# A change to a kernel

A Trainium2 kernel in raw Bass. Each change is traced through the code before it is run; then its result is given, and at the end why.

## The inputs

From the reference program:

~~~python
D_MODEL = 2048
BATCH = 1
SEQ = 256
DEPTH = 1
ATTN_WIDTH = D_MODEL // 2
CONV_WIDTH = D_MODEL - ATTN_WIDTH
D_MIX = ATTN_WIDTH + CONV_WIDTH
DIFF_HEAD_DIM = 64
N_DIFF_HEADS = ATTN_WIDTH // (2 * DIFF_HEAD_DIM)
CONV_KERNEL = 31
Q_BLOCK = 128
PEER_HEADS = 8
PEER_KEYS = 128
N_EXPERTS = PEER_KEYS * PEER_KEYS
PEER_TOPK = 16
PEER_KEY_DIM = 256
PEER_TOK_BLOCK = 64
EPS = 1e-6
IN_COLS = 3 * ATTN_WIDTH + 2 * CONV_WIDTH
kernel_name = "hybrid_diffattn_conformer_peer_block"
_drawn_inputs = setup_inputs
def setup_inputs(seed: int = 0) -> dict:
    key = jax.random.key(seed)
    ks = jax.random.split(key, 24)
    D = D_MODEL
    f32 = jnp.float32
    nrm = lambda k, shape, s: jax.random.normal(k, shape, f32) * s
    gain = lambda k, shape: 1.0 + nrm(k, shape, 0.05)
    return {
        "x": nrm(ks[0], (BATCH, SEQ, D), 1.0),
        "c": nrm(ks[1], (BATCH, D), 1.0),
        "w_ada": nrm(ks[2], (DEPTH, D, 6 * D), 0.2 * D ** -0.5),
        "b_ada": nrm(ks[3], (DEPTH, 6 * D), 0.01),
        "g_pre_mix": gain(ks[4], (DEPTH, D)),
        "g_post_mix": gain(ks[5], (DEPTH, D)),
        "g_pre_ffn": gain(ks[6], (DEPTH, D)),
        "g_post_ffn": gain(ks[7], (DEPTH, D)),
        "w_in": nrm(ks[8], (DEPTH, D, IN_COLS), D ** -0.5),
        "lambda_q1": nrm(ks[9], (DEPTH, DIFF_HEAD_DIM), 0.1),
        "lambda_k1": nrm(ks[10], (DEPTH, DIFF_HEAD_DIM), 0.1),
        "lambda_q2": nrm(ks[11], (DEPTH, DIFF_HEAD_DIM), 0.1),
        "lambda_k2": nrm(ks[12], (DEPTH, DIFF_HEAD_DIM), 0.1),
        "g_subln": gain(ks[13], (DEPTH, 2 * DIFF_HEAD_DIM)),
        "conv_w": nrm(ks[14], (DEPTH, CONV_KERNEL, CONV_WIDTH), CONV_KERNEL ** -0.5),
        "conv_b": nrm(ks[15], (DEPTH, CONV_WIDTH), 0.01),
        "conv_ln_g": gain(ks[16], (DEPTH, CONV_WIDTH)),
        "conv_ln_b": nrm(ks[17], (DEPTH, CONV_WIDTH), 0.01),
        "w_out": nrm(ks[18], (DEPTH, D_MIX, D), D_MIX ** -0.5),
        "peer_wq": nrm(ks[19], (DEPTH, D, PEER_HEADS * PEER_KEY_DIM), D ** -0.5),
        "peer_k1": nrm(ks[20], (DEPTH, PEER_KEYS, PEER_KEY_DIM // 2), (PEER_KEY_DIM // 2) ** -0.5),
        "peer_k2": nrm(ks[21], (DEPTH, PEER_KEYS, PEER_KEY_DIM // 2), (PEER_KEY_DIM // 2) ** -0.5),
        "peer_u": nrm(ks[22], (DEPTH, N_EXPERTS, D), D ** -0.5),
        "peer_v": nrm(ks[23], (DEPTH, N_EXPERTS, D), (PEER_HEADS * PEER_TOPK) ** -0.5),
    }
def setup_inputs(seed=0):
    import zlib
    import numpy as np
    out = dict(_drawn_inputs(seed))
    spreads = {}
    factors = {'g_pre_mix': 3.672,
     'g_post_mix': 4.355,
     'g_post_ffn': 8.0,
     'lambda_q1': 8.0,
     'lambda_k1': 8.0,
     'lambda_k2': 31.777,
     'g_subln': 5.113,
     'conv_b': 8.0,
     'conv_ln_g': 5.733,
     'conv_ln_b': 8.0,
     'lambda_q2': 2.778}
    for name, (base, spread) in spreads.items():
        noise = np.random.default_rng([zlib.crc32(name.encode()), seed]).standard_normal(out[name].shape)
        drawn = base * np.exp(spread * noise) if base else spread * noise
        out[name] = __import__('jax').numpy.asarray(drawn.astype(out[name].dtype))
    for name, factor in factors.items():
        out[name] = (out[name] * factor).astype(out[name].dtype)
    return out
~~~

## The kernel

This version passes the check below. Parts that the changes do not touch are left out, as marked.

~~~python
from contextlib import ExitStack
import math
import concourse.bass as bass
from concourse import mybir
P = 128
D = 2048
T = 256
TD = 192
TS = T - TD
SLICES = P // TS
KC = D // P
HEADS = 8
# ... lines 13 to 15 left out
CONV_CHUNKS = 8
PEER_HEADS = 8
KEYS = 128
# ... lines 19 to 25 left out
RING = 8
UNIT = 1024
UCH = UNIT // P
BLOCKS = D // P
PAIRS = HEADS // 2
QK_BLOCKS = 4
SLOTS = 4
EXPERT_BLOCKS = KEYS
def at(i, step, first):
    return first if i is None else i * step + first
class Phase:
    def __init__(self, before, n, per, plain=()):
# ... lines 38 to 50 left out
PH_UP = Phase(PH_WQ, EXPERT_BLOCKS // 32, 16)
# ... lines 52 to 54 left out
N_A, N_W = 5 * KC, 2 * KC + 6 * PAIRS
W_QKV, W_OUT = KC, KC + 6 * PAIRS
A_GATE, A_FFN = 2 * KC, 3 * KC
MOD_ORDER = list(range(A_GATE))
for p in range(PAIRS):
    MOD_ORDER += [A_GATE + 4 * p, A_GATE + 4 * p + 1] + [A_FFN + p] * (p > 0)
    MOD_ORDER += [A_GATE + 4 * p + 2] + [A_FFN + p] * (p == 0) + [A_GATE + 4 * p + 3]
# ... lines 62 to 67 stand in the diff
B_END = B_UP + EXPERT_BLOCKS
GROUPS = EXPERT_BLOCKS // 4
TOKEN_GROUPS = TD // 4
ROWS = PEER_HEADS * TOPK // SLICES
USE_FIRST, MASK_FIRST, PUT_FIRST = (5, 7, 9, 11, 13, 15), (4, 6, 8, 10, 12, 14), (7, 9, 11, 13, 15, 15)
USE, MASK, PUT = (1, 4, 6, 9, 12, 14), (0, 3, 5, 8, 11, 13), (3, 6, 8, 11, 14, 15)
# ... lines 74 to 87 left out
AXX = mybir.AxisListType.X
def build_block(nc, x, c, c_row, w_ada, w_gate_f, b_cols, g_cols, rows, w_front, lambdas, g_subln, conv_w,
                conv_vecs, peer_wq, peer_keys, peer_u, u_rows, peer_v, out):
    with ExitStack() as ctx:
        def sb(name, shape, dt=F32):
# ... lines 93 to 99 stand in the diff
        def region(start, *shape):
            n = int(math.prod(shape))
            v = big[:, start:start + n]
            if len(shape) == 2:
                v = v.rearrange("p (a b) -> p a b", b=shape[1])
# ... lines 105 to 113 left out
        upad = region(10240, CONV_CHUNKS, T + PAD)
        mix_junk = region(10240, D)
        convT = region(12528, CONV_CHUNKS, T)
        sig = region(14576, CONV_CHUNKS, T)
        conv_sq = region(14576, CONV_CHUNKS, T)
        yT = region(16624, HEADS, T)
# ... lines 120 to 127 left out
        conv_wt = region(24944, CONV_CHUNKS, TAPS)
        conv_v = region(25192, 3, CONV_CHUNKS)
# ... lines 130 to 134 left out
        keysT = region(30080, 2, KEYS)
# ... lines 136 to 138 left out
        s_all = region(12288, 16, 2 * KEYS)
# ... lines 140 to 145 left out
        st = region(rt, 2, KEYS)
        st2 = region(rt + 256, 2, KEYS)
# ... lines 148 to 160 left out
        ix16 = sb("ix16", [P, 2, TOPK], U32)
        pos16 = sb("pos16", [P, 3, TOPK], U32)
        with nc.sbuf_tensor("raw", [P, RING, UNIT], F32) as raw:
            pass
        w_low = sb("w_low", [P, RING, UNIT], F32R)
        with nc.sbuf_tensor("early", [P, 5 * D], F32) as early:
            pass
        a2 = sb("a2", [P, KC * 2 * T], F32R)
        w_hi = sb("w_hi", [P, 2, UNIT], F32R)
        a_pair = a2[:, :].rearrange("p (k m t) -> p k m t", m=2, t=T)
        a_hi, a_lo = a_pair[:, :, 0, :], a_pair[:, :, 1, :]
        gel_first_in = early[:, 0:KC * 2 * T].rearrange("p (q t) -> p q t", t=T)[:, KC:KC + 12, TD:T]
        a_down = a2[:, 0:8 * 2 * TD].rearrange("p (b c) -> p b c", c=2 * TD)
        acc_gate = early[:, 4 * D:5 * D]
        pairs = [raw[:, 2 * n:2 * n + 2, :].rearrange("p a b -> p (a b)") for n in range(RING // 2)]
        mod_slots = pairs
        w_slots = [early[:, n * D:(n + 1) * D] for n in range(4)]
        got = [region(24576 + n * D, D) for n in range(2)] + [early[:, 3072 + n * D:3072 + (n + 1) * D] for n in range(2)]
        ones = sb("ones", [P, P])
        ident = sb("ident", [P, P])
        iota = sb("iota", [P, P])
        cT = sb("cT", [P, KC])
        b_col = sb("b_col", [P, 4, KC])
        g_col = sb("g_col", [P, 2, KC])
        macc = sb("macc", [P, 4, KC])
        modc = sb("modc", [P, 4, KC])
        gsub = sb("gsub", [P, 1])
        x_st = sb("x_st", [P, 2])
        o_st = sb("o_st", [P, 4])
        m_ss, m_st = sb("m_ss", [P, 2, 4]), sb("m_st", [P, 2])
        x2_ss, x2_st = sb("x2_ss", [P, 2, 2]), sb("x2_st", [P, 2])
        f_ss, f_st = sb("f_ss", [P, 2, 4]), sb("f_st", [P, 2])
        sel_T = sb("sel_T", [P, 3, TD])
        stage = sb("stage", [P, 4, TD])
        oh = sb("oh", [P, 8 * P])
        masks = oh[:, :].rearrange("p (a t k) -> p a t k", a=2, k=P)
        gel_in = (oh[:, 0:4 * TD].rearrange("p (a t) -> p a t", t=TD), stage[:, :, :])
        row_ix = sb("row_ix", [P, ROWS], U32)
        row_gate, dots, row_act = sb("row_gate", [P, ROWS]), sb("dots", [P, ROWS]), sb("row_act", [P, ROWS])
        dots_now = sb("dots_now", [P, N_ROUTE_FIRST, 2])
        pair = sel_T[:, 0, :]
        low = sb("low", [P, TD], F32R)
        ident_r = sb("ident_r", [P, P], F32R)
        tiny = sb("tiny", [P, 32])
# ... lines 205 to 208 left out
        ps = ctx.enter_context(nc.psum_tensor("ps", [P, 8, 512], F32))
        x_saved = nc.dram_tensor("x_saved", (P, 2 * D), F32, kind="Internal").ap()
        gate_saved = nc.dram_tensor("gate_saved", (1, D), F32, kind="Internal").ap()
        gel_saved = nc.dram_tensor("gel_saved", (GROUPS, P, 4 * TD), F32, kind="Internal").ap()
        landed = [sem(f"landed{j}") for j in range(RING // 2)]
        mod_first = [sem(f"mod_first{j}") for j in range(SLOTS)]
        mod_in = [sem(f"mod_in{j}") for j in range(SLOTS)]
        w_in = [sem(f"w_in{j}") for j in range(SLOTS)]
        mod_used, w_used = sem("mod_used"), sem("w_used")
# ... lines 218 to 236 left out
        on_ready, oT_ready, y_ready = sem("on_ready"), sem("oT_ready"), sem("y_ready")
        lam_dots, lam_e = sem("lam_dots"), sem("lam_e")
        chan_sum = sem("chan_sum")
        ln_sum, ln_mean, ln_cent, ln_sq, ln_var, ln_root, ln_n, z_ready = (
            sem("ln_sum"), sem("ln_mean"), sem("ln_cent"), sem("ln_sq"), sem("ln_var"), sem("ln_root"),
# ... lines 242 to 247 stand in the diff
        turned, mod_f, h_hi, h_ready = sem("turned"), sem("mod_f"), sem("h_hi"), sem("h_ready")
        h_put = sem("h_put")
        x2_saved, x2_back = sem("x2_saved"), sem("x2_back")
        gate_f_sum, gate_f_made, gate_f_saved, gate_f_back = (sem("gate_f_sum"), sem("gate_f_made"),
                                                              sem("gate_f_saved"), sem("gate_f_back"))
# ... lines 253 to 271 left out
        at_hi, at_lo = sem("at_hi"), sem("at_lo")
        f_sq, f_gated, f_var, f_root, out_ready, out_done = (sem("f_sq"), sem("f_gated"), sem("f_var"),
                                                             sem("f_root"), sem("out_ready"), sem("out_done"))
        N_SMALL, N_LATE = 4, 4
        block = ctx.enter_context(nc.Block())
        def mod_arrived(n):
# ... lines 278 to 283 stand in the diff
        def _(sp):
            def bring(ph, i, w, block0=0, after=None):
                for n in range(ph.blocks):
                    block = ph.block + n
                    if block < RING // 2 and i is None:
                        sp.wait_ge(mod_used, N_A - SLOTS + block + 1)
                    else:
                        sp.wait_ge(split_used, at(i, ph.per, 2 * block - RING + 2))
                    src = w[block0 + n] if i is None else \
                        w[bass.ds(i * ph.blocks + block0 + n, 1)].rearrange("o p n -> (o p) n")
                    sp.dma_start(pairs[block % 4], src).then_inc(landed[block % 4], 16)
# ... lines 295 to 297 left out
            sp.dma_start(c_line, c_row.partition_broadcast(1)).then_inc(line_in, 16)
            for tt in range(2):
                sp.dma_start(x_tok[:, tt, :], x[tt]).then_inc(x_in, 16)
            def w_load(n):
                if n >= SLOTS:
                    sp.wait_ge(w_used, n - SLOTS + 1)
                sp.dma_start(w_slots[n % SLOTS], w_front[n]).then_inc(w_in[n % SLOTS], 16)
            for n in range(A_GATE):
                if n >= SLOTS:
                    sp.wait_ge(mod_used, n - SLOTS + 1)
                sp.dma_start(mod_slots[n % SLOTS], w_ada[n]).then_inc(mod_first[n % SLOTS], 16)
                if n % 2:
                    w_load(n // 2)
            for n in range(KC, N_W):
                w_load(n)
            def gel_group(g, i):
                src = gel_saved[g] if i is None else gel_saved[bass.ds(i * 2 + g, 1)].rearrange("o p n -> (o p) n")
                sp.dma_start(gel_in[g % 2].rearrange("p a t -> p (a t)"), src).then_inc(gel_back[g % 2], 16)
            def gel_first(j, i):
                if j == 7:
                    for half in range(2):
                        sp.wait_ge(gel_out[half], 16 * GROUPS)
                    gel_group(1, None)
                if j == 11:
                    sp.wait_ge(oh_used, TOKEN_GROUPS)
                    gel_group(2, None)
            def gel_next(j, i):
                if j in (3, 11):
                    g = 1 + j // 8
                    sp.wait_ge(at_made, at(i, 2, g - 1))
                    gel_group(g, i)
            def gel_last(j, i):
                if j == 3:
                    sp.wait_ge(at_made, GROUPS - 2)
                    gel_group(GROUPS - 1, None)
                if j == 7:
                    sp.wait_ge(at_lo, GROUPS // 2)
                    sp.dma_start(x_tok.rearrange("p a b -> p (a b)"), x_saved).then_inc(x2_back, 16)
                    sp.dma_start(gate_f, gate_saved[0, :].partition_broadcast(P)).then_inc(gate_f_back, 16)
            def gate_loads(j, i):
# ... lines 338 to 344 stand in the diff
            def gate_last(j, i):
                gate_loads(PH_WQ.s_end + j, None)
            for it in range(PH_WQ.n):
                bring(PH_WQ, it or None, peer_wq, 0, gate_loads)
            for ph, w, block0 in ((PH_UP, peer_u, 0), (PH_MID, peer_u, EXPERT_BLOCKS // 4),
                                  (PH_ROUTE, peer_u, EXPERT_BLOCKS // 2)):
                bring(ph, None, w, block0, gate_last if ph is PH_UP else None)
                with sp.Fori(1, ph.n) as i:
                    bring(ph, i, w, block0)
            for half in range(2):
                sp.wait_ge(gel_out[half], 16)
            sp.dma_start(gel_first_in, gel_saved[0].rearrange("p (q t) -> p q t", t=TS)).then_inc(gel_back[0], 16)
            bring(PH_DOWN, None, peer_v, 0, gel_first)
            with sp.Fori(1, PH_DOWN.n - 1) as i:
                bring(PH_DOWN, i, peer_v, 0, gel_next)
            bring(PH_DOWN, PH_DOWN.n - 1, peer_v, 0, gel_last)
            for n in range(4):
                tt, half = n // 2, slice((n % 2) * UNIT, (n % 2 + 1) * UNIT)
                sp.wait_ge(out_ready, n + 1)
                sp.dma_start(out[tt * P:(tt + 1) * P, half], ff_tok[:, tt, half]).then_inc(out_done, 16)
            sp.wait_ge(out_done, 64)
        @block.gpsimd
        def _(gp):
            gp.memset(ones[:, :], 1.0).then_inc(consts, 1)
            gp.memset(ident[:, :], 0.0).then_inc(pool, 1)
            gp.wait_ge(pool, 1)
            gp.affine_select(out=ident[:, :], in_=ident[:, :], compare_op=ALU.not_equal, fill=1.0, base=0,
                             pattern=[[-1, P]], channel_multiplier=1).then_inc(consts, 1)
            gp.iota(iota[:, :], pattern=[[1, P]], base=0, channel_multiplier=0,
                    allow_small_or_imprecise_dtypes=True).then_inc(consts, 1)
            gp.iota(distm[:, 0:128], pattern=[[-1, 128]], base=0, channel_multiplier=1,
                    allow_small_or_imprecise_dtypes=True).then_inc(pool, 1)
            gp.iota(distm[:, 128:384], pattern=[[-1, 256]], base=128, channel_multiplier=1,
                    allow_small_or_imprecise_dtypes=True).then_inc(pool, 1)
            gp.wait_ge(pool, 3)
            gp.affine_select(out=distm[:, 0:128], in_=distm[:, 0:128], compare_op=ALU.is_ge, fill=FAR, base=0,
                             pattern=[[-1, 128]], channel_multiplier=1).then_inc(consts, 1)
            gp.affine_select(out=distm[:, 128:384], in_=distm[:, 128:384], compare_op=ALU.is_ge, fill=FAR,
                             base=128, pattern=[[-1, 256]], channel_multiplier=1).then_inc(consts, 1)
            gp.memset(upad[:, :, 0:PAD], 0.0).then_inc(consts, 1)
            gp.memset(acc_gate, 0.0).then_inc(pool, 1)
            gp.wait_ge(pool, 4)
            gp.dma_start(acc_gate[0:1, :], rows[0:1, :]).then_inc(bias_in, 16)
# ... lines 388 to 394 stand in the diff
            def gather(n, table, where, done):
                gp.indirect_dma_start(where, None, table, bass.IndirectOffsetOnAxis(ap=row_ix[:, n:n + 1], axis=0))\
                    .then_inc(done, 16)
            v_rows = peer_v.rearrange("b p d -> (b p) d")
            gp.wait_ge(gate_f_saved, 16)
            gp.wait_ge(row_ix_in, 32)
            for n in range(ROWS):
                if n >= 2:
                    gp.wait_ge(row_used, n - 1)
                gather(n, u_rows, got[n % 2], row_in[n % 2])
            for n in range(ROWS):
                if n < 2:
                    gp.wait_ge(row_used, ROWS - 1 + n)
                elif n < 4:
                    gp.wait_ge(split_used, PH_DOWN.s)
                    gp.wait_ge(at_made, 1)
                else:
                    gp.wait_ge(v_row_used, n - 3)
                gather(n, v_rows, got[n % 4], v_row_in[n % 4])
        @block.scalar
        def _(act):
# ... lines 416 to 436 left out
            for b in range(8):
                act.wait_ge(xn_ready, b + 1)
                act.activation(hT[:, 2 * b:2 * b + 2, :].rearrange("p a b -> p (a b)"), ps[:, b, :], ACT.Copy)\
# ... lines 440 to 445 left out
            for ch in range(CONV_CHUNKS):
                if ch < 6:
                    act.wait_ge(glu_done, ch // 2 + 1)
                else:
                    act.wait_ge(w_used, KC)
                act.activation(sig[:, ch, :], ps[:, 4 + ch // 2, (ch % 2) * T:(ch % 2 + 1) * T], ACT.Sigmoid)\
                    .then_inc(sig_ready, 1)
            def put_qk(p, j):
                e = QK_BLOCKS * p + j
                act.wait_ge(w_used, W_QKV + 6 * p + j + 1)
                if p >= 2:
                    act.wait_ge(s_ready, 2 * p - 2)
                act.activation(qk[:, QK_BLOCKS * (p % 2) + j, :], ps[:, e % 2, 0:T], ACT.Copy).then_inc(qk_evac, 1)
            def put_v(p):
                act.wait_ge(w_used, W_QKV + 6 * p + 6)
                if p >= 2:
                    act.wait_ge(o_ready, 2 * p - 2)
                act.activation(v_tok[:, p % 2, :, :].rearrange("p a b -> p (a b)"), ps[:, 4, :], ACT.Copy)\
                    .then_inc(v_evac, 1)
            def exps(h):
                act.wait_ge(neg_max, h + 1)
                for m in range(2):
                    for qb, (a, b) in enumerate(((0, 128), (128, 384))):
# ... lines 469 to 472 left out
            def put_aT(h):
# ... lines 474 to 476 left out
                act.activation(aT[:, h % 2, :], ps[:, 6, 0:384], ACT.Copy).then_inc(aT_copied, 1)
# ... lines 478 to 486 left out
            def head_norm(p):
# ... lines 488 to 490 left out
                for col in range(4):
                    done = act.activation(o_n[:, col // 2, (col % 2) * P:(col % 2 + 1) * P],
                                          ps[:, 7, col * P:(col + 1) * P], ACT.Copy, scale=o_st[:, col:col + 1])
                done.then_inc(on_ready, 1)
            def put_y(p):
                act.wait_ge(oT_ready, p + 1)
                act.activation(yT[:, 2 * p:2 * p + 2, :].rearrange("p a b -> p (a b)"), ps[:, 6, :], ACT.Copy,
                               scale=gsub[:, 0:1]).then_inc(y_ready, 1)
            act.dma_start(g_row, rows[2, :].partition_broadcast(P)).then_inc(g_row_in, 16)
            for p in range(PAIRS):
# ... lines 501 to 523 left out
            act.activation(conv_sq, convT, ACT.Square).then_inc(ln_sq, 1)
            head_squares(HEADS - 2)
            put_aT(HEADS - 1)
            act.wait_ge(ln_var, 1)
            act.activation(stat[:, 1, :], stat[:, 1, :], ACT.Sqrt).then_inc(ln_root, 1)
            for ch in range(CONV_CHUNKS):
                act.wait_ge(ln_n, 1 + ch // 4)
                act.activation(convT[:, ch, :], convT[:, ch, :], ACT.Silu, bias=conv_v[:, 2, ch:ch + 1],
                               scale=conv_v[:, 1, ch:ch + 1]).then_inc(z_ready, 1)
            head_squares(HEADS - 1)
            head_norm(PAIRS - 1)
            put_y(PAIRS - 1)
            act.wait_ge(gate_made, 4)
            act.dma_start(g_row, rows[3, :].partition_broadcast(P)).then_inc(g_row_in, 16)
            def mix_square(half, n):
                col = 2 * half + n % 2
                act.activation(mix_junk[:, n * 512:(n + 1) * 512], ps[:, (MIX_FIRST, MIX_SECOND)[half][n], :], ACT.Square,
                               accum_out=m_ss[:, n // 2, col:col + 1]).then_inc(mix_sq, 1)
            def mix_squares_first():
                act.wait_ge(w_used, W_OUT + 8)
                for k, n in enumerate((2, 3, 0, 1)):
# ... lines 545 to 547 left out
            def mix_squares_tile(tt):
                act.wait_ge(mix_sq, 4 + 2 * tt)
                if tt:
                    act.wait_ge(w_used, N_W)
# ... lines 552 to 560 left out
            def hi(ph, j, i):
# ... lines 562 to 564 left out
                if j % 2 == 0:
                    act.wait_ge(landed[s // 2 % 4], at(i, 16 * ph.blocks // 4, 16 * (s // 8 + 1)))
                if h >= 2 or i is not None:
                    act.wait_ge(hi_used, ph.count(j, i, 2))
                    act.wait_ge(lo_ready, ph.count(j, i, 2))
# ... lines 570 to 576 stand in the diff
                if n >= 2:
                    act.wait_ge(x2_sq, n - 1)
                act.activation(mix_junk[:, (n % 2) * UNIT:(n % 2 + 1) * UNIT], x_tok[:, n // 2, (n % 2) * UNIT:(n % 2 + 1) * UNIT], ACT.Square,
                               accum_out=x2_ss[:, n // 2, n % 2:n % 2 + 1]).then_inc(x2_sq, 1)
            def x2_sqrt(tt):
# ... lines 582 to 596 left out
            act.wait_ge(w_used, N_W)
# ... lines 598 to 601 left out
            def high_chunk(k):
# ... lines 603 to 606 left out
                act.activation(a_hi[:, k, :], h_full[:, k, :], ACT.Copy).then_inc(h_hi, 1)
# ... lines 608 to 612 left out
            def put_q(blk):
                bank = (MIX_SECOND + MIX_FIRST)[blk // 2]
                act.activation(qT[:, blk, :], ps[:, bank, (blk % 2) * T:(blk % 2 + 1) * T], ACT.Copy)\
                    .then_inc(gemm_evac, 1)
            def copy_scores(k):
                n = (0, 1, 4, 5, 2, 3, 6, 7)[k]
                act.wait_ge(sc_ready, k + 1)
                act.activation(s_all[:, 2 * n:2 * n + 2, :],
                               ps[:, MIX_SECOND[k % 4], :].rearrange("p (a b) -> p a b", a=2), ACT.Copy)\
                    .then_inc(sc_copied, 1)
            act.activation(ident_r[:, :], ident[:, :], ACT.Copy).then_inc(ident_put, 1)
# ... lines 624 to 638 left out
            def put_low(b0, i, per):
                act.wait_ge(split_used, at(i, 2 * per, 2 * b0 + 2))
                act.activation(low[:, :], ps[:, b0 % 2, TD:2 * TD], ACT.Copy).then_inc(low_put, 1)
            def gelu(b0, i, per):
                b = b0 - B_UP
                act.wait_ge(summed, at(i, per, b + 1))
                if b % 2 == 0 and (b >= 4 or i is not None):
                    act.wait_ge(gel_out[b // 2 % 2], at(i, 4 * per, 16 * (b // 4)))
                act.activation(stage[:, b % 4, :], ps[:, b0 % 2, 0:TD], ACT.Gelu).then_inc(gemm_evac, 1)
            def save_pair(b, i, per):
                act.wait_ge(gemm_evac, at(i, per, B_UP + b + 1))
                half = b // 2 % 2
                cols = slice(half * 2 * TD, (half + 1) * 2 * TD)
                dst = gel_saved[b // 4, :, cols] if i is None else \
                    gel_saved[bass.ds(i * (per // 4) + b // 4, 1), :, cols].rearrange("o p n -> (o p) n")
                act.dma_start(dst, stage[:, 2 * half:2 * half + 2, :].rearrange("p a t -> p (a t)"))\
                    .then_inc(gel_out[half], 16)
            def put_weights(g, i):
                act.wait_ge(oh_used, at(i, 6, g + 1))
                act.activation(routed_by_token[:, bass.ds(at(i, 24, 4 * g), 4), :],
                               ps[:, 2 + g % 6, :].rearrange("p (a b) -> p a b", a=4), ACT.Copy).then_inc(w_evac, 1)
# ... lines 660 to 674 left out
            for j in range(PH_UP.per):
# ... lines 676 to 680 left out
                if j == 6:
                    for n in range(2):
                        act.activation(h_twice[:, :, n * TS:(n + 1) * TS], h_full[:, :, TD:T], ACT.Copy)\
# ... lines 684 to 687 left out
                if j == 14:
                    for g in range(4):
                        act.wait_ge(h_turned, g + 1)
                        act.activation(h_tok[:, g * 512:(g + 1) * 512], ps[:, 4 + g, :], ACT.Copy)\
# ... lines 692 to 725 left out
            def high_group(g, i, made):
                act.wait_ge(at_made, made)
                b = 4 * (g % 2)
                act.activation(a_down[:, b:b + 4, P:P + TD], routed_v[:, bass.ds(at(i, 8, 4 * g), 4), :], ACT.Copy)\
                    .then_inc(at_hi, 1)
            def down(i, last=False):
                for j in range(PH_DOWN.per):
                    if i is not None or j >= 2:
# ... lines 734 to 751 left out
            def put_second(b):
                act.wait_ge(split_used, PH_DOWN.s_end - 1 + b // 6)
                act.activation(f_second[:, (b - 4) * 512:(b - 3) * 512], ps[:, b, :], ACT.Copy).then_inc(f_put_act, 1)
# ... lines 755 to 778 left out
        def _(pe):
            def add_low(b, i, per):
                pe.wait_ge(low_put, at(i, per, b - B_UP + 1))
                pe.matmul(ps[:, b % 2, 0:TD], ident_r[:, :], low[:, :], start=False, stop=True,
                          skip_group_check=True).then_inc(summed, 1)
            def product(ph, n, i, ahead=None):
# ... lines 785 to 789 left out
                for half in range(2):
# ... lines 791 to 795 left out
                    if j in ph.plain:
                        for k in range(UCH):
                            kc = half * UCH + k
                            done = pe.matmul(ps[:, b % 2, 0:TD], raw[:, s % RING, k * P:(k + 1) * P],
                                             h_full[:, kc, 0:TD], start=False, stop=False, skip_group_check=True)
# ... lines 801 to 803 left out
                    for k in range(UCH):
                        kc = half * UCH + k
                        done = pe.matmul(ps[:, b % 2, 0:2 * TD].rearrange("p (m t) -> p m t", m=2),
                                         w_hi[:, ph.nth(j) % 2, k * P:(k + 1) * P], a_pair[:, kc, :, 0:TD], start=kc == 0,
                                         stop=False, skip_group_check=True)
                    done.then_inc(hi_used, 1)
                    pe.wait_ge(lo_ready, ph.count(j, i))
                    for k in range(UCH):
                        kc = half * UCH + k
                        done = pe.matmul(ps[:, b % 2, 0:TD], w_low[:, s % RING, k * P:(k + 1) * P], a_hi[:, kc, 0:TD],
                                         start=False, stop=False, skip_group_check=True)
# ... lines 815 to 830 left out
            for k in range(KC):
                n = k
                pe.wait_ge(*w_arrived(n))
                pe.wait_ge(h_made_first, k + 1)
                for ch in range(CONV_CHUNKS):
                    for b in (ch, 8 + ch):
                        done = pe.matmul(ps[:, b // 2, (b % 2) * T:(b % 2 + 1) * T],
                                         w_slots[n % SLOTS][:, b * P:(b + 1) * P], hT[:, k, :],
                                         start=k == 0 and b % 2 == 0, stop=k == KC - 1, skip_group_check=True)
                    if k == KC - 1 and ch in (1, 3, 5):
                        done.then_inc(glu_done, 1)
                done.then_inc(w_used, 1)
            def qk_block(p, j):
# ... lines 844 to 848 left out
                pe.wait_ge(*w_arrived(n))
                for kc in range(KC):
                    done = pe.matmul(ps[:, e % 2, 0:T], w_slots[n % SLOTS][:, kc * P:(kc + 1) * P], hT[:, kc, :],
                                     start=kc == 0, stop=kc == KC - 1)
                done.then_inc(w_used, 1)
            def v_half(p, half):
                n = W_QKV + 6 * p + 4 + half
                pe.wait_ge(*w_arrived(n))
                for k in range(KC // 2):
                    kc = half * (KC // 2) + k
                    for tt in range(2):
                        done = pe.matmul(ps[:, 4, tt * T:(tt + 1) * T], hT[:, kc, tt * P:(tt + 1) * P],
                                         w_slots[n % SLOTS][:, k * T:(k + 1) * T],
                                         start=kc == 0 and tt == 0, stop=kc == KC - 1, skip_group_check=True)
                done.then_inc(w_used, 1)
            def scores(h):
# ... lines 865 to 867 left out
                place = QK_BLOCKS * (h // 2 % 2) + h % 2
                q, k = qk[:, place, :], qk[:, place + 2, :]
# ... lines 870 to 874 left out
            def turn_probs(h):
# ... lines 876 to 878 left out
                if h % 2 == 0 and h:
                    pe.wait_ge(y_ready, h // 2)
# ... lines 881 to 884 left out
            def values(h):
                p, cols = h // 2, slice((h % 2) * P, (h % 2 + 1) * P)
# ... lines 887 to 893 left out
                pe.matmul(ps[:, 7, first], aT[:, h % 2, 0:128], v_tok[:, p % 2, 0, cols], start=True, stop=True)
                pe.matmul(ps[:, 7, second], aT[:, h % 2, 128:256], v_tok[:, p % 2, 0, cols], start=True, stop=False)
                pe.matmul(ps[:, 7, second], aT[:, h % 2, 256:384], v_tok[:, p % 2, 1, cols], start=False,
# ... lines 897 to 903 left out
            for p in range(PAIRS):
# ... lines 905 to 917 left out
                else:
                    pe.wait_ge(glu_ready, CONV_CHUNKS)
# ... lines 920 to 928 left out
            def mixed(place):
                if 6 <= place < 14:
                    return convT[:, place - 6, :]
                return yT[:, place if place < 6 else place - 8, :]
            def mix_step(half, j, banks=range(4)):
                n = W_OUT + 8 * half + j
                pe.wait_ge(*w_arrived(n))
                for k in range(2):
                    place = 2 * j + k
                    if 6 <= place < 14:
                        pe.wait_ge(z_ready, place - 5)
                    else:
                        pe.wait_ge(y_ready, j + 1 if j < 3 else PAIRS)
                    for bank in banks:
                        tt, cols = bank // 2, k * UNIT + (bank % 2) * 512
                        done = pe.matmul(ps[:, (MIX_FIRST, MIX_SECOND)[half][bank], :],
                                         mixed(place)[:, tt * P:(tt + 1) * P], w_slots[n % SLOTS][:, cols:cols + 512],
                                         start=place == 0, stop=place == KC - 1, skip_group_check=True)
                if 3 in banks:
                    done.then_inc(w_used, 1)
                elif j == 7:
                    done.then_inc(mix_first, 1)
            pe.wait_ge(qk_evac, QK_BLOCKS * PAIRS)
            pe.wait_ge(v_evac, PAIRS)
            mix_step(0, 0)
# ... lines 954 to 956 left out
            mix_step(0, 1)
# ... lines 958 to 960 left out
            mix_step(0, 2)
            values(HEADS - 1)
            mix_step(0, 3)
            mix_step(0, 4)
            turn_heads(PAIRS - 1)
            mix_step(0, 5)
            mix_step(0, 6)
            pe.wait_ge(mod_used, MOD_GATES)
            pe.wait_ge(ln_var, 1)
            pe.wait_ge(y_ready, PAIRS)
            for g in range(4):
                done = pe.matmul(ps[:, MIX_SECOND[g], :], ones[:, :], acc_gate[:, g * 512:(g + 1) * 512],
                                 start=True, stop=True)
# ... lines 974 to 984 stand in the diff
            def turn_x2(k, tt):
                return pe.matmul(turned_chunk(k)[:, tt * P:(tt + 1) * P], x_tok[:, tt, k * P:(k + 1) * P],
                                 diag[:, tt, :], start=True, stop=True)
            def query_blocks(u):
                k, banks = u % KC, (MIX_SECOND, MIX_FIRST)[u // KC]
                def part(blk, w, a, m):
                    return pe.matmul(ps[:, banks[blk // 2], (blk % 2) * T:(blk % 2 + 1) * T],
                                     w[:, blk * P:(blk + 1) * P], a[:, k, :],
                                     start=k == 0 and m == 0 and blk % 2 == 0, stop=k == KC - 1 and m == 2,
                                     skip_group_check=True)
                pe.wait_ge(hi_ready, u + 1)
                for blk in range(8):
                    part(blk, w_hi[:, u % 2], a_hi, 0)
                    done = part(blk, w_hi[:, u % 2], a_lo, 1)
                done.then_inc(hi_used, 1)
                pe.wait_ge(lo_ready, u + 1)
                for blk in range(8):
                    done = part(blk, w_low[:, u % RING], a_hi, 2)
# ... lines 1003 to 1022 left out
            def expert_scores(k):
                n = (0, 1, 4, 5, 2, 3, 6, 7)[k]
                for j in range(4):
                    r, half = 2 * n + j // 2, j % 2
                    tt, h = 1 - r // 8, r % 8
                    done = pe.matmul(ps[:, MIX_SECOND[k % 4], j * KEYS:(j + 1) * KEYS],
# ... lines 1029 to 1069 left out
            def weights(g, i):
                pe.wait_ge(oh_ready, at(i, 6, g + 1))
                if i is not None:
# ... lines 1073 to 1077 left out
            def turn_choice():
                pe.wait_ge(sel_ready, 1)
                for n, src in enumerate((idx1, idx2, gates)):
                    flat = src.rearrange("p r k -> p (r k)")
# ... lines 1082 to 1100 left out
            def down(i):
                for j in range(PH_DOWN.per):
# ... lines 1103 to 1107 left out
                    high, lower = w_hi[:, j % 2], w_low[:, j % RING]
                    for m, (tt, a, w) in enumerate(((0, first, high), (0, low, high), (1, second, high),
                                                    (0, first, lower), (1, second, lower))):
# ... lines 1111 to 1113 left out
                        for n in range(2):
                            done = pe.matmul(ps[:, 4 * tt + 2 * (j % 2) + n, :], a, w[:, n * 512:(n + 1) * 512],
                                             start=i is None and blk == 0 and m in (0, 2), stop=False,
                                             skip_group_check=True)
# ... lines 1118 to 1126 left out
            for g in range(4):
                cols = slice(g * 512, (g + 1) * 512)
# ... lines 1129 to 1132 left out
                pe.matmul(ps[:, 4 + g, :], pair[:, 0:P], acc[:, cols], start=True, stop=False, skip_group_check=True)
                pe.matmul(ps[:, 4 + g, :], pair[:, TS:TD], f_second[:, cols], start=False, stop=True,
                          skip_group_check=True).then_inc(f_paired, 1)
        @block.vector
        def _(dve):
# ... lines 1138 to 1144 left out
            def make_masks(g, i):
                if i is not None or g:
# ... lines 1147 to 1155 left out
            def lo(ph, j, i):
                where = MASK if i is not None else MASK_FIRST
                if ph is PH_ROUTE and j in where:
                    make_masks(where.index(j), i)
                s, h = ph.s + j, ph.nth(j)
                if j not in ph.plain:
                    dve.wait_ge(hi_ready, ph.count(j, i))
                    dve.tensor_tensor(w_low[:, s % RING, :], raw[:, s % RING, :], w_hi[:, h % 2, :].bitcast(F32),
                                      ALU.subtract).then_inc(lo_ready, 1)
# ... lines 1165 to 1168 left out
            def dots_at(j, i, halves, row0, per):
# ... lines 1170 to 1172 left out
                first = (0 if row0 == ROW_MID else ROW_ROUTE_FIRST) if i is None else row0 - per
                buf, cols = (first + n) % 2, slice(half * UNIT, (half + 1) * UNIT)
                if half == 0:
                    dve.wait_ge(row_in[buf], at(i, 16 * per // 2, 16 * ((first + n) // 2 + 1)))
                if n == 0 and half == 0:
                    if i is not None or row0 != ROW_MID:
# ... lines 1179 to 1182 left out
                d = dve.tensor_tensor_reduce(got[buf][:, cols], got[buf][:, cols], h_tok[:, cols], 1.0, 0.0, ALU.mult,
# ... lines 1184 to 1191 left out
            def gate_f_step(n):
                g, half = n // 2, slice((n % 2) * UNIT, (n % 2 + 1) * UNIT)
# ... lines 1194 to 1200 left out
            def column_sum(nth):
                n, group, k = MOD_AT[nth], (nth // A_FFN) * 2 + nth % 2, (nth % A_FFN) // 2
                dve.wait_ge(*mod_arrived(n))
                dve.tensor_tensor_reduce(mod_slots[n % SLOTS], mod_slots[n % SLOTS], c_all, 1.0, 0.0, ALU.mult, ALU.add,
                                         macc[:, group, k:k + 1]).then_inc(mod_used, 1)
            def gate_step(k):
# ... lines 1207 to 1213 left out
                dve.scalar_tensor_tensor(acc_gate, mod_slots[n % SLOTS], cT[:, k:k + 1], acc_gate, ALU.mult, ALU.add)\
                    .then_inc(mod_used, 1)
            def column_sums(a, b):
                for nth in range(a, b):
                    column_sum(A_FFN + nth)
# ... lines 1219 to 1245 left out
            def conv_taps(a, b):
                for step in range(a, b):
                    ch, j = 2 * (step // (2 * TAPS)) + step % 2, step % (2 * TAPS) // 2
                    if j == 0:
                        dve.tensor_scalar(convT[:, ch, :], upad[:, ch, 0:T], conv_wt[:, ch, 0:1],
                                          conv_v[:, 0, ch:ch + 1], ALU.mult, ALU.add).then_inc(tap, 1)
                    else:
                        dve.wait_ge(tap, step - 1)
                        dve.scalar_tensor_tensor(convT[:, ch, :], upad[:, ch, j:j + T], conv_wt[:, ch, j:j + 1],
                                                 convT[:, ch, :], ALU.mult, ALU.add).then_inc(tap, 1)
            s_read_m = (s_first, s_read)
            def head_scores(h):
# ... lines 1258 to 1263 left out
                for m in range(2):
                    dve.wait_ge(s_read_m[m], h + 1)
                    for qb, (a, b) in enumerate(((0, 128), (128, 384))):
# ... lines 1267 to 1270 left out
            def head_combine(h):
# ... lines 1272 to 1275 left out
                for qb, (a, b) in enumerate(((0, 128), (128, 384))):
                    done = dve.tensor_scalar(p[:, 1, a:b], p[:, 1, a:b], r[:, 2 + qb:3 + qb], None, ALU.mult)
                link(done)
                for qb, (a, b) in enumerate(((0, 128), (128, 384))):
# ... lines 1280 to 1288 left out
            def sum_channels(src):
                dve.tensor_reduce(stat[:, 1, :], src.rearrange("p c t -> p t c"), AXX, ALU.add).then_inc(chan_sum, 1)
            for ch in range(CONV_CHUNKS):
# ... lines 1292 to 1294 left out
            dve.wait_ge(glu_ready, CONV_CHUNKS)
# ... lines 1296 to 1302 left out
            column_sums(0, 1)
# ... lines 1304 to 1306 left out
            link(dve.tensor_tensor(neg_lam, lam_exp[:, 1:2], lam_exp[:, 0:1], ALU.subtract))
            link(dve.tensor_scalar(neg_lam, neg_lam, -LAMBDA_INIT, None, ALU.add))
            for p in range(1, PAIRS):
# ... lines 1310 to 1317 left out
                column_sums(p, p + 1)
# ... lines 1319 to 1328 left out
            dve.wait_ge(tap, TAPS * CONV_CHUNKS)
            sum_channels(convT)
            column_sums(4, 5)
            dve.wait_ge(ln_sum, 1)
            dve.tensor_scalar(stat[:, 0, :], ps[:, 2, 0:T], 1.0 / (P * CONV_CHUNKS), None, ALU.mult)\
                .then_inc(ln_mean, 1)
            dve.wait_ge(ln_mean, 1)
            dve.tensor_tensor(convT, convT, bcast_t(stat[:, 0, :], 8), ALU.subtract).then_inc(ln_cent, 1)
# ... lines 1337 to 1339 left out
            column_sums(5, 7)
            dve.wait_ge(ln_sum, 2)
            dve.tensor_scalar(stat[:, 1, :], ps[:, 3, 0:T], 1.0 / (P * CONV_CHUNKS), EPS, ALU.mult, ALU.add)\
                .then_inc(ln_var, 1)
            column_sums(7, 8)
            dve.wait_ge(ln_root, 1)
            link(dve.reciprocal(stat[:, 1, :], stat[:, 1, :]))
            dve.wait_ge(ln_cent, 1)
            for half in range(2):
                chans = convT[:, 4 * half:4 * half + 4, :]
                dve.tensor_tensor(chans, chans, bcast_t(stat[:, 1, :], 4), ALU.mult).then_inc(ln_n, 1)
            column_sums(8, 11)
# ... lines 1352 to 1365 stand in the diff
                dve.tensor_tensor(mg[:, n // 2, cols], ps[:, (MIX_FIRST, MIX_SECOND)[half][n], :], gate_row[:, cols],
                                  ALU.mult).then_inc(mix_gated, 1)
            dve.wait_ge(w_used, W_OUT + 8)
            for n in range(4):
# ... lines 1370 to 1376 stand in the diff
                else:
                    dve.wait_ge(mix_first, 1)
                gate_mix(1, 2 * tt)
                dve.wait_ge(mix_sq, 4 + 2 * tt + 1)
                gate_mix(1, 2 * tt + 1)
# ... lines 1382 to 1397 left out
            def residual(n):
                tt, half = n // 2, slice((n % 2) * UNIT, (n % 2 + 1) * UNIT)
# ... lines 1400 to 1414 left out
            column_sums(2 * KC - 1, 2 * KC)
# ... lines 1416 to 1425 left out
            def low_chunk(k):
                dve.wait_ge(h_put, k + 1)
                dve.wait_ge(h_hi, k + 1)
                dve.tensor_tensor(a_lo[:, k, :], h_full[:, k, :], a_hi[:, k, :].bitcast(F32), ALU.subtract)\
# ... lines 1430 to 1441 left out
            def experts(ph, q, i, base, row0):
# ... lines 1443 to 1451 left out
                early = ph is PH_UP and i is None and q == 0
                second = ph is PH_UP and i is None and q == 1
                def lo_first(n):
                    if not early:
                        lo(ph, j0 + n, i)
                if early:
# ... lines 1458 to 1462 left out
                dve.wait_ge(sc_copied, 4 if early else 8)
# ... lines 1464 to 1494 left out
                dve.tensor_scalar(gates[:, bass.ds(r, 1), :].rearrange("p o n -> p (o n)"), top16, top16[:, 0:1],
                                  None, ALU.subtract)
# ... lines 1497 to 1507 left out
            def gate_row_out():
                dve.wait_ge(gate_f_sum, 1)
                dve.wait_ge(g_row_in, 32)
                for g in range(4):
                    cols = slice(g * 512, (g + 1) * 512)
                    dve.tensor_tensor(gate_row[:, cols], ps[:, 4 + g, :], g_row[:, cols], ALU.mult)\
# ... lines 1514 to 1524 left out
            link(dve.scalar_tensor_tensor(expert_f, idx1[:, 0:PEER_HEADS, :], float(KEYS), idx2[:, 0:PEER_HEADS, :],
# ... lines 1526 to 1539 left out
            dve.tensor_copy(sel_T[:, 0:2, :], ps[:, 2, :].rearrange("p (a b) -> p a b", a=2)[:, :, 0:TD])
            link(dve.tensor_copy(sel_T[:, 2, :], ps[:, 3, 0:TD]))
# ... lines 1542 to 1550 left out
            def low_group(g, i):
# ... lines 1552 to 1554 left out
                dve.tensor_tensor(a_down[:, b:b + 4, 0:P], routed_v[:, blocks, 0:P],
                                  a_down[:, b:b + 4, P:2 * P].bitcast(F32), ALU.subtract)
                dve.tensor_tensor(a_down[:, b:b + 4, P + TD:2 * TD], routed_v[:, blocks, P:TD],
                                  a_down[:, b:b + 4, 2 * P:P + TD].bitcast(F32), ALU.subtract).then_inc(at_lo, 1)
# ... lines 1559 to 1570 left out
            def add_row(m, i):
                n, half, cols = m // 2, m % 2, slice((m % 2) * UNIT, (m % 2 + 1) * UNIT)
# ... lines 1573 to 1590 left out
            dve.memset(pair[:, P:TD], 0.0).then_inc(pair_made, 1)
# ... lines 1592 to 1600 left out
            def f_gate(tt, g):
                cols = slice(g * 512, (g + 1) * 512)
# ... lines 1603 to 1689 left out
~~~

## The check

Each version is built for the chip and then run in the instruction-level simulator with its race detector on. The run must end, and the outputs must be finite and agree with the reference within bounds. A version can fail by a data race, a semaphore race, a deadlock, NaN or inf, wrong values, a read of memory that it has not written, or a refusal by the build. The simulator fills memory that was never written with NaN and refuses most reads of bytes that still belong to an earlier tile.

## Change 1, to the kernel above

~~~diff
--- before.py
+++ after.py
@@ -62,6 +62,7 @@
 MOD_GATES = len(MOD_ORDER)
 MOD_ORDER += range(A_FFN + PAIRS, N_A)
 MOD_AT = {nth: n for n, nth in enumerate(MOD_ORDER)}
+SPLIT_STEPS, W_SPLIT = 5, W_OUT + 8
 GATE_AT = [7, 7] + [min(2 * g + 8, g + 22) for g in range(2, KC)]
 MIX_FIRST, MIX_SECOND = (0, 1, 4, 5), (2, 3, 6, 7)
 B_UP = PH_UP.block
@@ -93,7 +94,15 @@
             return ctx.enter_context(nc.sbuf_tensor(name, shape, dt))
         def sem(name):
             return ctx.enter_context(nc.semaphore(name))
-        big = sb("big", [P, KEYS * TD + 3 * D])
+        with nc.sbuf_tensor("big", [P, KEYS * TD + 3 * D], F32) as big:
+            pass
+        sb("below", [P, 14576])
+        z_rest = sb("z_rest", [P, D], F32R)
+        sb("between", [P, D])
+        z_split = sb("z_split", [P, 3 * D], F32R)
+        sb("above", [P, KEYS * TD + 3 * D - 14576 - 5 * D])
+        z_conv = (z_split[:, 0:D], z_split[:, D:2 * D])
+        z_head = (z_split[:, 2 * D:3 * D], z_rest[:, :])
         routed = big[:, 0:KEYS * TD]
         routed_v = routed.rearrange("p (i t) -> p i t", t=TD)
         routed_by_token = routed.rearrange("p (i t) -> p t i", t=TD)
@@ -242,6 +251,8 @@
             sem("ln_n"), sem("z_ready"))
         gate_sum_ready, gate_made = sem("gate_sum_ready"), sem("gate_made")
         mix_first = sem("mix_first")
+        z_hi, z_lo = sem("z_hi"), sem("z_lo")
+        mix_hi, mix_lo, mix_hi_used = sem("mix_hi"), sem("mix_lo"), sem("mix_hi_used")
         mix_sq, mix_gated, m_var, m_root = sem("mix_sq"), sem("mix_gated"), sem("m_var"), sem("m_root")
         x2_ready, x2_sq, x2_var, x2_root, x2_diag = (sem("x2_ready"), sem("x2_sq"), sem("x2_var"),
                                                      sem("x2_root"), sem("x2_diag"))
@@ -278,6 +289,9 @@
             if n < A_GATE:
                 return mod_first[n % SLOTS], 16 * (n // SLOTS + 1)
             return mod_in[n % SLOTS], 16 * ((n - A_GATE) // SLOTS + 1)
+        def split_unit(where, u):
+            start = (W_SPLIT + u // 2) % SLOTS * D + u % 2 * UNIT
+            return where[:, start:start + UNIT]
         def w_arrived(n):
             return w_in[n % SLOTS], 16 * (n // SLOTS + 1)
         @block.sync
@@ -338,7 +352,7 @@
                 u = j + PH_WQ.per * (i or 0)
                 for g in [g for g in range(KC) if GATE_AT[g] == u]:
                     if g < 2:
-                        sp.wait_ge(y_ready, PAIRS)
+                        sp.wait_ge(w_used, N_W)
                     else:
                         sp.wait_ge(ada_used, 2 * (g - 1))
                     sp.dma_start(gate_in_ring[:, g % 2, :], w_gate_f[g]).then_inc(gate_f_in[g % 2], 16)
@@ -388,7 +402,7 @@
             for n in range(A_GATE, N_A):
                 gp.wait_ge(mod_used, max(A_GATE, n - SLOTS + 1))
                 gp.dma_start(mod_slots[n % SLOTS], w_ada[n]).then_inc(mod_in[n % SLOTS], 16)
-            gp.wait_ge(y_ready, PAIRS)
+            gp.wait_ge(w_used, N_W)
             gp.memset(acc_last, 0.0).then_inc(pool, 1)
             gp.wait_ge(pool, 5)
             gp.dma_start(acc_last[0:1, :], rows[1:2, :]).then_inc(last_bias_in, 16)
@@ -570,7 +584,23 @@
                 act.activation(w_hi[:, h % 2, :], raw[:, s % RING, :], ACT.Copy).then_inc(hi_ready, 1)
             def wq_hi(u):
                 hi(PH_WQ, u % PH_WQ.per, u // PH_WQ.per or None)
+            act.wait_ge(y_ready, PAIRS)
+            act.wait_ge(z_ready, CONV_CHUNKS)
+            act.activation(z_conv[0], convT.rearrange("p a b -> p (a b)"), ACT.Copy).then_inc(z_hi, 1)
+            act.activation(z_head[0], yT.rearrange("p a b -> p (a b)"), ACT.Copy).then_inc(z_hi, 1)
+            act.wait_ge(gate_sum_ready, 1)
+            def mix_high(u):
+                if u % 2 == 0:
+                    act.wait_ge(*w_arrived(W_SPLIT + u // 2))
+                if u >= 2:
+                    act.wait_ge(mix_hi_used, u - 1)
+                    act.wait_ge(mix_lo, u - 1)
+                act.activation(w_hi[:, u % 2, :], split_unit(early, u), ACT.Copy).then_inc(mix_hi, 1)
+            mix_high(0)
+            mix_high(1)
             mix_squares_first()
+            for u in range(2, 2 * SPLIT_STEPS):
+                mix_high(u)
             def x2_squares(n):
                 act.wait_ge(x2_ready, n + 1)
                 act.wait_ge(mix_sq, 6 + n // 2 * 2)
@@ -974,11 +1004,34 @@
             done.then_inc(gate_sum_ready, 1)
             mix_step(0, 7)
             pe.wait_ge(gate_made, 4)
-            for j in range(5):
-                mix_step(1, j)
-            for j in range(5, 8):
+            def split_step(j):
+                for k in range(2):
+                    u, place = 2 * j + k, 2 * j + k
+                    src, at_place = (z_conv, place - 6) if 6 <= place < 14 else (z_head, place if place < 6 else place - 8)
+                    def part(bank, m, w):
+                        tt, cols = bank // 2, bank % 2 * 512
+                        return pe.matmul(ps[:, MIX_SECOND[bank], :],
+                                         src[m][:, at_place * T + tt * P:at_place * T + (tt + 1) * P],
+                                         w[:, cols:cols + 512], start=place == 0 and m == 0 and w is high, stop=False,
+                                         skip_group_check=True)
+                    high, lower = w_hi[:, u % 2, :], split_unit(a2, u)
+                    pe.wait_ge(mix_hi, u + 1)
+                    if u == 0:
+                        pe.wait_ge(z_lo, 2)
+                    for bank in range(4):
+                        part(bank, 0, high)
+                    for bank in range(4):
+                        done = part(bank, 1, high)
+                    done.then_inc(mix_hi_used, 1)
+                    pe.wait_ge(mix_lo, u + 1)
+                    for bank in range(4):
+                        done = part(bank, 0, lower)
+                done.then_inc(w_used, 1)
+            for j in range(SPLIT_STEPS):
+                split_step(j)
+            for j in range(SPLIT_STEPS, 8):
                 mix_step(1, j, (0, 1))
-            for j in range(5, 8):
+            for j in range(SPLIT_STEPS, 8):
                 mix_step(1, j, (2, 3))
             def turned_chunk(k):
                 return ps[:, MIX_FIRST[k % 4], 0:T]
@@ -1352,14 +1405,25 @@
             heads_variance(PAIRS - 1)
             column_sums(11, 12)
             heads_scale(PAIRS - 1)
-            column_sums(12, 19)
+            column_sums(12, 14)
+            for n, (src, where) in enumerate(((convT, z_conv), (yT, z_head))):
+                dve.wait_ge(z_hi, n + 1)
+                dve.tensor_tensor(where[1], src.rearrange("p a b -> p (a b)"), where[0].bitcast(F32), ALU.subtract)\
+                    .then_inc(z_lo, 1)
+            column_sums(14, 18)
             dve.wait_ge(gate_sum_ready, 1)
             dve.wait_ge(g_row_in, 16)
             for g in range(4):
                 cols = slice(g * 512, (g + 1) * 512)
                 dve.tensor_tensor(gate_row[:, cols], ps[:, MIX_SECOND[g], :], g_row[:, cols], ALU.mult)\
                     .then_inc(gate_made, 1)
-            column_sums(19, 22)
+            def mix_low(u):
+                dve.wait_ge(mix_hi, u + 1)
+                dve.tensor_tensor(split_unit(a2, u), split_unit(early, u), w_hi[:, u % 2, :].bitcast(F32), ALU.subtract)\
+                    .then_inc(mix_lo, 1)
+            mix_low(0)
+            mix_low(1)
+            column_sums(18, 20)
             dve.wait_ge(gate_made, 4)
             def gate_mix(half, n):
                 cols = slice(half * UNIT + n % 2 * 512, half * UNIT + (n % 2 + 1) * 512)
@@ -1370,7 +1434,12 @@
                 if n >= 2:
                     dve.wait_ge(mix_sq, n - 1)
                 gate_mix(0, n)
-            column_sums(22, 2 * KC - 1)
+            for u in range(2, 2 * SPLIT_STEPS):
+                mix_low(u)
+                if u not in (3, 6):
+                    n = 20 + u - 2 - (u > 3) - (u > 6)
+                    column_sums(n, n + 1)
+            column_sums(26, 2 * KC - 1)
             def gate_tile(tt):
                 if tt:
                     dve.wait_ge(w_used, N_W)
~~~

### Trace

1. Hunks in order.
- Constants: `SPLIT_STEPS, W_SPLIT = 5, W_OUT + 8`.
- `big` is allocated and released, then `below`, `z_rest`, `between`, `z_split` and `above` are allocated. `z_conv` and `z_head` are F32R views.
- New semaphores: `z_hi`, `z_lo`, `mix_hi`, `mix_lo`, `mix_hi_used`.
- `split_unit` picks half a slot in `early` or `a2`.
- SP: the gate loads with g < 2 wait on `w_used` N_W instead of `y_ready`.
- Pool: the `acc_last` memset waits on `w_used` N_W.
- ACT: two `z_hi` copies, a wait on `gate_sum_ready`, and `mix_high` for ten units around `mix_squares_first()`.
- PE: `split_step` for j = 0..4 replaces `mix_step(1, j)` into banks 2, 3, 6, 7.
- DVE, first part: two `z_lo` subtractions before the `gate_made` loop, then `mix_low(0)` and `mix_low(1)`.
- DVE, second part: `mix_low(2..9)` interleaved with column sums.

2. Layout. `big` held 128*192 + 3*2048 = 30720 elements. The new pieces are 14576 + 2048 + 2048 + 6144 + (30720 - 14576 - 10240 = 5904) = 30720, so there is no growth.
`z_rest` covers 14576..16624, the bytes of `sig` and `conv_sq`. `between` covers 16624..18672, which is `yT`. `z_split` covers 18672..24816, below `conv_wt` at 24944.
The regions inside 18672..24816 are declared in left-out lines, so their reuse cannot be fully closed.
For `conv_sq`, ACT writes it at `ln_sq`. DVE passes `dve.wait_ge(ln_sum, 2)` before the new write to `z_head[1]`. The use in between is left out.

3. Slots. KC = 16 and PAIRS = 4, so W_OUT = 16 + 24 = 40, W_SPLIT = 48 and N_W = 56.
- Unit 0: start = 48 % 4 * 2048 = 0.
- Unit 1: start = 1024.
- Unit 5: (48+2) % 4 * 2048 + 1024 = 5120.
- Unit 9: (48+4) % 4 = 0, start = 1024.

These match `w_slots[n % SLOTS]`. `a2` is 16*2*256 = 8192 elements over the first four D of `early`, so `mix_low` writes in place over the raw unit at equal offsets. `mix_low(u)` waits for `mix_hi` u+1, so the ACT read of the raw unit has completed.

4. Does the reload of slot 0 by n = 52 overtake a reader? SP waits for `w_used` 49. That is the increment after `split_step(0)`, whose `done` is the last matmul on `lower` of unit 1. PE passed `mix_lo` 2 before it. The Trainium skill's tensor engine page states that matmuls complete in program order, so all readers are finished. Closed by `done.then_inc(w_used, 1)` in `split_step`. The total stays at 56, since steps 5..7 increment once each through `if 3 in banks`.

5. `w_hi` holds 2*1024 elements over `early[4D:5D]`, which is `acc_gate`. Could `mix_high(0)` overwrite it while PE sums the gate? ACT has `act.wait_ge(gate_sum_ready, 1)` first, and that increment sits on the last of the four ones-by-`acc_gate` matmuls. Closed.
For reuse, u = 2 waits for `mix_hi_used` 1 and `mix_lo` 1, and u = 9 waits for 8 of each. The DVE and PE reads of the buffer from u-2 are covered.

6. Matmul operands. Both sides of `part` are F32R: `z_conv`/`z_head` against `w_hi` or `a2`. `start` is true only at place 0, m = 0, with `high`, once per bank in 2, 3, 6, 7. Later parts accumulate. Places 0..5 come from `z_head` and 6..9 from `z_conv` chunks 0..3, agreeing with `mixed`. Step 5 begins at place 10 with the plain path. The high*high, low*high and high*lower terms are all present.

7. Can the new waits all be met? On ACT, the code after the head norms is, in order:
- `put_y(PAIRS - 1)`
- `act.wait_ge(gate_made, 4)`
- `act.dma_start(g_row, rows[3, :]...)`
- function definitions
- the new `act.wait_ge(y_ready, PAIRS)`, `act.wait_ge(z_ready, CONV_CHUNKS)` and the copies with `.then_inc(z_hi, 1)`

The left-out lines in this stretch all stand inside function bodies, or between definitions. The diff does not touch `act.wait_ge(gate_made, 4)`. So the first `z_hi` increment can be issued only after `gate_made` reaches 4.

8. Who raises `gate_made`? The DVE loop `for g in range(4)` with `.then_inc(gate_made, 1)`, which gives exactly four and is the count PE waits for before half 1. In the new DVE order:
- `heads_scale(PAIRS - 1)`
- `column_sums(12, 14)`
- the loop with `dve.wait_ge(z_hi, n + 1)`
- `column_sums(14, 18)`
- `dve.wait_ge(gate_sum_ready, 1)`
- the `gate_made` loop

So DVE stops at `z_hi` 1 with `gate_made` at 0.

9. Can another source break the circle? `z_hi` is new and is incremented only by the two ACT copies. All printed `gate_made` increments are the four on DVE after the `z_hi` wait. Before the change nothing on DVE at this point depended on ACT passing its `gate_made` wait. The values are:
- ACT: needs `gate_made` >= 4, has 0.
- DVE: needs `z_hi` >= 1, has 0.

Neither can move. The wait is attached to each engine's own in-order stream, so no later increment is reached.

10. PE at that moment: the gate sums need `mod_used` MOD_GATES. MOD_GATES is the length of the order list after the pairs, 32 + 4*5 = 52. The column sums past 14 and some gate steps sit behind the DVE stop, and in any case PE stops at `gate_made` 4 before half 1. SP and Pool then stall on `mod_used` and `w_used`. Nothing frees ACT or DVE.

11. Remaining places. The SP and Pool waits moved to `w_used` N_W are later than before, and the PE steps reaching 56 need no `acc_last` or gate load on the printed lines. `mix_squares_first` waits for `w_used` W_OUT + 8 = 48, raised by `mix_step(0, 7)`, which is independent of units 2 and up. For the column sums in the last hunk, u = 2, 4, 5, 7, 8, 9 gives n = 20, 21, 22, 23, 24, 25, then 26 onward, with none skipped or repeated.

12. Weighing. The overlays of `z_split` on unseen regions are only possible faults. The ACT/DVE circle of steps 7 to 9 is certain on every schedule and comes before any `split_step` runs. The forecast is a deadlock: ACT at `gate_made` 4, DVE at `z_hi` 1.

Verdict before the run: it deadlocks (chance of passing: 3 in 100).

### Result

The version deadlocked.

~~~text
DeadlockException: Deadlock detected!
simulate(): machine quiescent with 15 timeline(s) still parked — deadlock:
  Core 0: DVE waits for ACT, ACT waits for DVE.
  The program has branches, so an instruction said to be still to come may never run.
  Core 0: DVE is stuck at I-8897 (TensorTensor, kernel.py:1411): z_hi (Sem180) is 0 and must be >= 1. ACT I-1715 (Activation, kernel.py:589) would add 1, but comes 2 instructions aft
~~~

## Trying a fix

Steps 7 to 9 of the trace found this circle. The message's `z_hi` 0, needed >= 1, is DVE's wait before the first `z_lo` subtraction, and the ACT Activation it names is the first `z_hi` copy, behind `act.wait_ge(gate_made, 4)`. The message is cut after "2 instructions aft". The subtractions must follow the `gate_made` loop.

~~~diff
--- before.py
+++ after.py
@@ -1406,10 +1406,5 @@
             column_sums(11, 12)
             heads_scale(PAIRS - 1)
-            column_sums(12, 14)
-            for n, (src, where) in enumerate(((convT, z_conv), (yT, z_head))):
-                dve.wait_ge(z_hi, n + 1)
-                dve.tensor_tensor(where[1], src.rearrange("p a b -> p (a b)"), where[0].bitcast(F32), ALU.subtract)\
-                    .then_inc(z_lo, 1)
-            column_sums(14, 18)
+            column_sums(12, 18)
             dve.wait_ge(gate_sum_ready, 1)
             dve.wait_ge(g_row_in, 16)
@@ -1418,4 +1413,8 @@
                 dve.tensor_tensor(gate_row[:, cols], ps[:, MIX_SECOND[g], :], g_row[:, cols], ALU.mult)\
                     .then_inc(gate_made, 1)
+            for n, (src, where) in enumerate(((convT, z_conv), (yT, z_head))):
+                dve.wait_ge(z_hi, n + 1)
+                dve.tensor_tensor(where[1], src.rearrange("p a b -> p (a b)"), where[0].bitcast(F32), ALU.subtract)\
+                    .then_inc(z_lo, 1)
             def mix_low(u):
                 dve.wait_ge(mix_hi, u + 1)
~~~

DVE now raises `gate_made` to 4 before it waits for `z_hi`, so ACT passes, makes both copies, and DVE raises `z_lo` to 2. `split_step(0)` waits for that. `mix_low(0)` needs `mix_hi` 1, for which ACT needs only unit 48's load and `gate_sum_ready`. The column sums still run 12 to 17, then 18 onward. The remaining risk is a race that the deadlock hid: the regions under `z_split` and the first reuse of `w_hi` rest partly on left-out lines. Chance of passing: 80 in 100.

The patched version passed the check.

The pass confirms that the circle is gone and that the simulator meets no second fault; the patched version was not run on a chip. The patch cures the fault and keeps the split, giving up the overlap of the `z_lo` subtractions with the wait for `gate_sum_ready`. "must follow the `gate_made` loop" is too strong: moving ACT's copies before `act.wait_ge(gate_made, 4)` would also break the circle. "unit 48's load" is load 48, which holds units 0 and 1.

## Why change 1 failed

The deciding rule is from the code: each engine takes its own stream in order, so an increment behind a wait cannot feed a partner which feeds that wait only after its own wait for the increment. Before the change, the waits of DVE for ACT's later work, such as those for `mix_sq`, stood after its four `gate_made` increments. A chip would hang as well (not run): the Trainium skill's page on debugging hangs lists unsatisfiable semaphore waits as a cause.

The trace in hindsight. Steps 7 to 9 decided it, with both sides of the cycle right. Step 10 is false where it says "some gate steps sit behind the DVE stop". MOD_GATES is 52, but the last sum before the stop, `column_sum(A_FFN + 13)`, uses entry 52 + 9 = 61, whose load waits for `mod_used` 58. The count had therefore passed 52, and PE is held by `gate_made` 4, not by the gate sums. The column sums from 14 on do sit behind the stop, but are not among the 52. Step 7 rested on left-out lines when it said what they hold; the message, cut before it names ACT's wait, fits that order, and the pass of the patched version bears it out. Step 2's doubt about overlays in unseen regions is settled for the simulator by the patched version, which keeps that layout.

To carry over. When a change adds a handshake between two in-order engines, list each engine's waits in emission order and check that the new increment does not stand behind an older wait which the partner feeds only after its own new wait.
